# A change to a kernel

A Trainium2 kernel in raw Bass. Each change is traced through the code before it is run; then its result is given, and at the end why.

## The inputs

From the reference program:

~~~python
D_MODEL = 2048
BATCH = 1
SEQ = 256
DEPTH = 2
N_MIXERS = 2
POOL_WINDOWS = (2, 4, 8, 16)
N_POOL_GROUPS = 4
POOL_GROUP_DIM = D_MODEL // N_POOL_GROUPS
ATTN_PATTERNS = ((128, 1), (512, 4), (2048, 16))
N_ATTN_GROUPS = 3
HEAD_DIM = 128
N_SLOTS = 8
GROUP_WIDTH = N_SLOTS * HEAD_DIM
QKV_WIDTH = 3 * N_ATTN_GROUPS * GROUP_WIDTH
BLOCK = 128
N_TOTAL_HEADS = N_ATTN_GROUPS * N_SLOTS
D_FF = 4 * D_MODEL
LN_EPS = 1e-5
DEEPNORM_ALPHA = (2 * DEPTH) ** 0.25
DEEPNORM_BETA = (8 * DEPTH) ** -0.25
N_POOL_LAYERS = (DEPTH + 1) // 2
N_ATTN_LAYERS = DEPTH // 2
DEPTH_2 = 1
MIX_WIDTH = D_MODEL
SSM_WIDTH = MIX_WIDTH // 2
SSM_GROUP = 16
SSM_GROUPS = SSM_WIDTH // SSM_GROUP
SSM_STATE = 64
DT_MIN = 1e-3
DT_MAX = 1e-1
QK_NOPE_DIM = 128
QK_ROPE_DIM = 64
V_HEAD_DIM = 128
MLA_WIDTH = MIX_WIDTH - SSM_WIDTH
MLA_HEADS = MLA_WIDTH // V_HEAD_DIM
Q_LORA_RANK = D_MODEL // 4
KV_LORA_RANK = D_MODEL // 8
ROPE_THETA = 10000.0
Q_BLOCK = 128
CONV_WIDTH = 3
RMS_EPS = 1e-6
def setup_inputs(seed=0):
    out = dict(first_inputs(seed))
    for name, value in second_inputs(seed + 1).items():
        if name != "x":
            out[name + "_2"] = value
    return out
def setup_inputs(seed=0):
    import zlib
    import numpy as np
    out = dict(_drawn_inputs(seed))
    spreads = {}
    factors = {'attn_norm_w_2': 3.322,
     'ssm_lambda_re_2': 200.0,
     'ssm_lambda_im_2': 32.088,
     'ssm_log_dt_2': 35.856,
     'ssm_b_re_2': 44.576,
     'ssm_b_im_2': 45.088,
     'ssm_c_re_2': 44.448,
     'ssm_c_im_2': 44.68,
     'ssm_b_glu_2': 3.357}
    for name, (base, spread) in spreads.items():
        noise = np.random.default_rng([zlib.crc32(name.encode()), seed]).standard_normal(out[name].shape)
        drawn = base * np.exp(spread * noise) if base else spread * noise
        out[name] = __import__('jax').numpy.asarray(drawn.astype(out[name].dtype))
    for name, factor in factors.items():
        out[name] = (out[name] * factor).astype(out[name].dtype)
    return out
~~~

## The kernel

This version passes the check below. Parts that the changes do not touch are left out, as marked.

~~~python
from contextlib import ExitStack
import concourse.bass as bass
from concourse import mybir
F32 = mybir.dt.float32
F32R = mybir.dt.float32r
I32 = mybir.dt.int32
ALU = mybir.AluOpType
ACT = mybir.ActivationFunctionType
AX = mybir.AxisListType
P = 128
T = 256
D = 2048
DT = D // P
# ... lines 14 to 17 left out
CW = 2048
# ... lines 19 to 28 left out
PAD = 16
# ... lines 30 to 33 left out
SCAN_DVE = 12
# ... lines 35 to 66 left out
CONSTS = (("ident", P), ("causal", 384), ("slope", 24), ("twin", P),
          ("count", 4 * PAD), ("freq", 1), ("turns", 1), ("quarter", 1), ("right", 1), ("sign", 1), ("ln_eps", 1), ("rms_eps", 1), ("gated_eps", 1))
# ... lines 69 to 90 left out
X_PARTS = ((0, 2), (2, 4), (4, 8), (8, 12), (12, 16))
W_PARTS = ((0, 0, 1), (0, 1, 2), (0, 2, 3), (0, 3, 4), (1, 0, 2), (1, 2, 4), (2, 0, 2), (2, 2, 4), (3, 0, 2), (3, 2, 4))
ENDS = [n for n, (_, _, j1) in enumerate(W_PARTS) if j1 == 4]
INNER = {n: i for i, n in enumerate(n for n in range(len(W_PARTS)) if n not in ENDS)}
WITH_X = {0: 0, 2: 1, 4: 2, 6: 3, 8: 4}
# ... lines 96 to 112 left out
class Steps:
    def __init__(self, eng, sem):
        self.eng, self.sem, self.n, self.it, self.per = eng, sem, 0, None, 0
# ... lines 116 to 118 left out
    def settle(self):
        if self.it is None:
            self.eng.wait_ge(self.sem, self.n)
        else:
            self.eng.wait_ge(self.sem, self.it * self.per + self.n)
    def enter(self, it, per):
        self.it, self.per, self.start = it, per, self.n
    def leave(self, times):
        assert self.n - self.start == self.per, (self.n - self.start, self.per)
        self.it = None
        self.n = self.start + self.per * times
def build(nc, x_t, x_rows, gain_rows, weights, ssm_compact, ssm_skip, features, consts, dist_table, ssm_lam, positions, out):
    with ExitStack() as ctx:
        def sem(name):
            return ctx.enter_context(nc.semaphore(name))
# ... lines 134 to 170 left out
        x_in = at("x_in", 32, [P, DT, T])
# ... lines 172 to 184 left out
        u_pad = at("u_pad", 48, [P, 4, 4, PAD + T])
        pool_turns = at("pool_turns", 88, [P, 2, 512])
        win_a = at("win_a", 65, [P, 4, PAD + T])
        win_b = at("win_b", 69.25, [P, 4, PAD + T])
# ... lines 189 to 244 left out
        mla_hi = at("mla_hi", 73, [P, 8, T], F32R)
        mla_lo = at("mla_lo", 81, [P, 8, T], F32R)
        ps = ctx.enter_context(nc.psum_tensor("ps", [P, 8, 512], F32))
        drive_dram = nc.dram_tensor("drive_tables", (PAIRS, P, 2 * P), F32, kind="Internal").ap()
        read_dram = nc.dram_tensor("read_tables", (PAIRS, P, 3 * P), F32, kind="Internal").ap()
        def half(bank, h):
            return ps[:, bank, h * T:(h + 1) * T]
        def block_ps(b):
            return ps[:, 2 * b:2 * b + 2, :].rearrange("p b (h t) -> p (b h) t", t=T)
        def wait_used(eng, q, s=SLOTS - 1):
            eng.wait_ge(chunk_used, q * SLOTS + (SLOTS + s + 1))
        def up_quad(q0, g, per):
            return q0 if isinstance(g, int) and g == 0 else g * per + (q0 - 1)
        def m_buf(slot, a, b):
            return m_io[:, slot % 2, a:b, :].rearrange("p a t -> p (a t)")
        def fcol(name, i):
            return feat[:, bass.ds(FEAT[name] + i, 1)]
        def ccol(name, a=0, n=None, rows=P):
            n = dict(CONSTS)[name] - a if n is None else n
            return const[0:rows, CONST[name] + a:CONST[name] + a + n]
        landed = [sem(f"landed{i}") for i in range(SLOTS)]
# ... lines 266 to 272 stand in the diff
        tail_done, tok_var, tok_std, tok_xc, tok_turned, tok_y, x_scaled, row_used = (
            sem(n) for n in ("tail_done", "tok_var", "tok_std", "tok_xc", "tok_turned", "tok_y", "x_scaled", "row_used"))
        rows_landed = {n: sem("rows_landed_" + n) for n in ("mix0", "mlp0", "mix1", "mlp1", "final")}
        rows_biased, rows_squared, first_rstd = sem("rows_biased"), sem("rows_squared"), sem("first_rstd")
        block_free = sem("block_free")
        final_gained, final_rstd, final_scaled = sem("final_gained"), sem("final_rstd"), sem("final_scaled")
        down_free = sem("down_free")
        up_made, up_turned, up_moved = sem("up_made"), sem("up_turned"), sem("up_moved")
        rows_made, rows_staged, rows_turned = sem("rows_made"), sem("rows_staged"), sem("rows_turned")
        hidden_ready, hidden_hi, hidden_lo = sem("hidden_ready"), sem("hidden_hi"), sem("hidden_lo")
        conv_start, conv_done, sig_ready = sem("conv_start"), sem("conv_done"), sem("sig_ready")
        pad_ready, summed, pooled, pooled_hi, pooled_lo = (sem(n) for n in ("pad_ready", "summed", "pooled", "pooled_hi", "pooled_lo"))
        y_hi, y_lo, powers_ready = sem("y_hi"), sem("y_lo"), sem("powers_ready")
        norm_sq, norm_var, norm_std, norm_y, norm_hi, norm_lo = (
            sem(n) for n in ("norm_sq", "norm_var", "norm_std", "norm_y", "norm_hi", "norm_lo"))
        qk_made, qk_turned, qk_moved, v_ready = (sem(n) for n in ("qk_made", "qk_turned", "qk_moved", "v_ready"))
        scores_done, shift_ready, exp_done, prob_ready = sem("scores_done"), sem("shift_ready"), sem("exp_done"), sem("prob_ready")
        turned, turned_copied, head_done, head_hi, head_lo = (sem(n) for n in ("turned", "turned_copied", "head_done", "head_hi", "head_lo"))
        compact_landed, skip_landed, job_ready, job_turned, job_lags, job_copied, lags_copied, inner_ready, reads_stored, drive_stored, inner_stored = (
            sem(n) for n in ("compact_landed", "skip_landed", "job_ready", "job_turned", "job_lags", "job_copied", "lags_copied",
                             "inner_ready", "reads_stored", "drive_stored", "inner_stored"))
# ... lines 294 to 297 left out
            sem(n) for n in ("drive_done", "state_copied", "scan_done", "scan_rest_done", "y_done", "y_ready"))
        x_tail_free, mla_sq, mla_var, mla_root = sem("x_tail_free"), sem("mla_sq"), sem("mla_var"), sem("mla_root")
        ssm_sq, ssm_var, ssm_root, ssm_high, ssm_low, y_other = (sem(n) for n in ("ssm_sq", "ssm_var", "ssm_root", "ssm_high", "ssm_low", "y_other"))
        gelu_ready, gelu_hi_ready, gelu_lo_ready, glu_sig, gated = (
            sem(n) for n in ("gelu_ready", "gelu_hi_ready", "gelu_lo_ready", "glu_sig", "gated"))
        v_made, v_copied = sem("v_made"), sem("v_copied")
        m_q, m_q_copied, m_kv_copied, k_wave_ready, rope_done, rope_ready, m_score, m_shift, m_exp, m_prob, m_turned, m_pt, m_out, m_out_copied = (
            sem(n) for n in ("m_q", "m_q_copied", "m_kv_copied", "k_wave_ready", "rope_done", "rope_ready", "m_score", "m_shift", "m_exp", "m_prob",
                             "m_turned", "m_pt", "m_out", "m_out_copied"))
        act_steps, dve_steps, pool_steps = sem("act_steps"), sem("dve_steps"), sem("pool_steps")
        source = {"q": [(block_free, 2 + BLOCK["proj"] + 3)], "kv": [(block_free, 2 + BLOCK["proj"] + 4)]}
        def norm_tmp(name):
            return {"q": q_tmp, "kv": kv_tmp}[name][:]
        def norm_ps(name):
            return half({"q": 0, "kv": 1}[name], 0)
        def down_ps(nb):
            return ps[:, 4 + 2 * (nb % 2):6 + 2 * (nb % 2), :]
        def fill_bank(kind, nb):
            n = FILL[kind, nb]
            return 0 if n == 5 else 2 if n >= 6 and n % 2 == 0 else 6
        def rows_of(a, nb):
# ... lines 319 to 324 stand in the diff
        def scan_hop(eng, step, tmp, pairs, n, prev, cur, level, m):
            a, b = (tmp[:, i, 0:2 * n * m].rearrange("p (r s b) -> p r s b", r=2, s=n) for i in range(2))
            re = hop[:, level, 0:1, pairs].unsqueeze(3).to_broadcast([P, 2, n, m])
            cross = hop[:, level, 1:3, pairs].unsqueeze(3).to_broadcast([P, 2, n, m])
            step(eng.tensor_tensor(a, prev, re, ALU.mult))
            step(eng.tensor_tensor(b, prev[:, ::-1], cross, ALU.mult))
            step.settle()
            step(eng.tensor_tensor(a, a, b, ALU.add))
            step.settle()
            step(eng.tensor_tensor(cur, cur, a, ALU.add))
            step.settle()
        def scan_steps(eng, step, tmp, first, n, j0, j1):
            pairs = slice(first, first + n)
            sv = scan_view(pairs)
            for j in range(j0, j1):
                scan_hop(eng, step, tmp, pairs, n, sv[:, :, :, j - 1], sv[:, :, :, j], 0, 8)
        def scan_levels(eng, step, tmp, first, n):
            pairs = slice(first, first + n)
            ends = scan_view(pairs)[:, :, :, ROUND - 1]
            for level in range(3):
                d = 1 << level
                scan_hop(eng, step, tmp, pairs, n, ends[:, :, :, 0:8 - d], ends[:, :, :, d:8], 1 + level, 8 - d)
        def scan_carry(eng, step, tmp, first, n):
# ... lines 348 to 350 left out
            for r, (pa, pb, o) in enumerate(((pow_re, pow_im, ALU.subtract), (pow_im, pow_re, ALU.add))):
                tgt = sv[:, r, :, 0:m, 1:8]
                step(eng.tensor_tensor(fa, pa[:, pairs, 0:m].unsqueeze(3).to_broadcast(shape),
                                       sv[:, 0, :, m, 0:m].unsqueeze(2).to_broadcast(shape), ALU.mult))
                step(eng.tensor_tensor(fb, pb[:, pairs, 0:m].unsqueeze(3).to_broadcast(shape),
                                       sv[:, 1, :, m, 0:m].unsqueeze(2).to_broadcast(shape), ALU.mult))
                step.settle()
                step(eng.tensor_tensor(tgt, tgt, fa, ALU.add))
                step.settle()
                step(eng.tensor_tensor(tgt, tgt, fb, o))
                step.settle()
        def scan_shift(eng, step, first, n):
            pairs = slice(first, first + n)
            step(eng.memset(state[:, :, pairs, 0:1], 0.0))
            step(eng.tensor_copy(state[:, :, pairs, 1:8], state[:, :, pairs, 8 * ROUND:8 * ROUND + 7]))
            step.settle()
        def times(eng, step, tmp, re, nim, re0, nim0, f_re, f_im, f_nim):
            for out_, fa, fb in ((re, f_re, f_im), (nim, f_nim, f_re)):
                step(eng.tensor_tensor(out_, re0, fa, ALU.mult))
                step(eng.tensor_tensor(tmp, nim0, fb, ALU.mult))
                step.settle()
                step(eng.tensor_tensor(out_, out_, tmp, ALU.add))
                step.settle()
        def copy_y(op, hf, n, rest, low=None):
            a, k = n // 4, n % 4
            banks, tiles = (slice(4, 6), slice(0, 4)) if hf == 0 else (slice(6, 7), slice(4, 6)) if (rest if low is None else low) else (slice(7, 8), slice(6, 8))
            src = ps[32 * k:32 * k + 32, banks, :].rearrange("p n (c a x) -> p (n c) a x", c=2, a=4)[:, :, a].rearrange(
                "p c (j b) -> p c j b", j=ROUND)
            dst = y_mix[32 * a:32 * a + 32, tiles, :].rearrange("p c (b j k) -> p c k j b", j=ROUND, k=STEP)[:, :, k]
            return op(dst, src, *rest)
        @block.sync
        def _(sp):
            def load(q, s, width=CW):
# ... lines 384 to 400 stand in the diff
                    for s in range(SLOTS):
                        load(q, s, widths[s])
            def load_row(name):
                sp.dma_start(row[name][:], gain_rows[ROWS[name]].partition_broadcast(P)).then_inc(rows_landed[name[:-2]], 16)
            load_quads(1, 2)
            sp.dma_start(const[:], consts).then_inc(const_landed, 16)
            load_quads(2, 3)
            sp.dma_start(feat[:], features).then_inc(feat_landed, 16)
            sp.dma_start(lam[:], ssm_lam).then_inc(lam_landed, 16)
            sp.dma_start(pos_i, positions.partition_broadcast(P)).then_inc(lam_landed, 16)
            sp.dma_start(dist[:].rearrange("p g c -> p (g c)"), dist_table).then_inc(dist_landed, 16)
            sp.dma_start(resid[:], x_rows.rearrange("(a p) c -> p a c", p=P)).then_inc(resid_landed, 16)
            load_quads(3, QUAD["mlp0"] + 2)
            sp.wait_ge(y_lo, 4)
            wait_used(sp, QUAD["pool_group"])
            load_row("mix0_g")
            load_row("mix0_b")
            load_quads(QUAD["mlp0"] + 2, QUAD["attn"] + 2)
            sp.wait_ge(drive_stored, 16 + 16 * JOBS)
            sp.wait_ge(reads_stored, 32 + 32 * JOBS)
            sp.wait_ge(inner_stored, 16 + 16 * JOBS)
            load_row("mlp0_g")
            load_quads(QUAD["attn"] + 2, QUAD["attn"] + 6)
            sp.wait_ge(row_used, 1)
            load_row("mlp0_b")
            load_quads(QUAD["attn"] + 6, QUAD["mlp1"] + 2)
            wait_used(sp, QUAD["attn_out"] + 1)
# ... lines 428 to 432 left out
            def load_drive(b):
                sp.dma_start(drive_tab[:, b % 3], drive_dram[8 * b:8 * b + 8].rearrange("n p c -> p n c")
                             .rearrange("p n (r c) -> p n r c", r=2)).then_inc(drive_landed[b % 3], 16)
            def load_read(hf):
                sp.dma_start(read_tab[:], read_dram[16 * hf:16 * hf + 16].rearrange("n p c -> p n c")
# ... lines 438 to 442 left out
            sp.wait_ge(norm_lo, LO0["attn2"] + 8)
# ... lines 444 to 446 left out
            sp.wait_ge(drive_done, 2)
            load_drive(3)
            load_mixer(10, 15)
            sp.wait_ge(drive_done, 8)
            load_read(0)
            load_mixer(15, 18)
            sp.wait_ge(y_done, 1)
# ... lines 454 to 456 left out
            sp.wait_ge(norm_lo, LO0["ffn2"] + 8)
# ... lines 458 to 460 left out
            for h in range(2):
                c = slice(1024 * h, 1024 * h + 1024)
                sp.wait_ge(tok_y, 2 * h + 2)
                sp.dma_start(ov[:, 0, c], out_rows[:, 0, c]).then_inc(out_landed, 16)
            for nb in (1, 3):
                c = slice(512 * nb, 512 * nb + 512)
                sp.wait_ge(tok_y, 4 + nb // 2 + 1)
                sp.dma_start(ov[:, 1, c], out_rows[:, 1, c]).then_inc(out_landed, 16)
            sp.wait_ge(out_landed, 96)
        @block.scalar
        def _(act):
            step = Steps(act, act_steps)
            def hi1(q, s, width=CW):
                act.wait_ge(landed[s], q * 16 + 16)
                act.wait_ge(chunk_used, q * SLOTS + (s + 1))
                act.activation(whi[:, s, 0:width], raw[:, s, 0:width], ACT.Copy).then_inc(hi_ready, 1)
            def hi4(q, widths=(CW,) * 4):
                for s in range(SLOTS):
                    hi1(q, s, widths[s])
# ... lines 480 to 493 left out
            def norm_high(name, dst_hi):
# ... lines 495 to 498 left out
                for p in range(PIECES[k]):
                    act.wait_ge(norm_y, t0 + p + 1)
                    act.activation(dst_hi[:, p * w:p * w + w, :], y[:, p * w:p * w + w, :], ACT.Copy).then_inc(norm_hi, 1)
# ... lines 502 to 504 left out
            def x_piece(name, y, tt, p):
# ... lines 506 to 510 left out
                for i in range(4):
                    k = 4 * p + i
                    o, turned_x = y[:, p, i, :], ps[:, TURNED_IN[name][tt][p], i * P:i * P + P]
                    if bias is None:
                        ins = act.activation(o, turned_x, ACT.Copy, scale=fcol(gain, g0 + k))
# ... lines 516 to 519 left out
                act.activation(xhi[:, 4 * p:4 * p + 4, tt * P:tt * P + P], y[:, p], ACT.Copy).then_inc(norm_hi, 1)
            def stage(tt):
# ... lines 522 to 525 left out
                act.activation(staged[:, tt, :], ps[:, ROWED_IN["attn2"] + tt, :], ACT.Copy).then_inc(rows_staged, 1)
            def move_up(b, dst, turns, func):
                act.wait_ge(up_turned, b * 2 + 2)
                for i in range(4):
                    for j in range(4):
                        src = turns[32 * i:32 * i + 32].rearrange("p t (k q c) -> p q t k c", q=4, c=32)[:, j]
                        to = dst[32 * j:32 * j + 32].rearrange("p k (t i c) -> p i t k c", t=2, c=32)[:, i]
                        ins = act.activation(to, src, func)
# ... lines 534 to 561 left out
            def table_out(j, last=False):
# ... lines 563 to 572 left out
                for i in range(STEP):
                    rows = slice(32 * i, 32 * i + 32)
                    ins = act.activation(lag_out[rows, :, 32 * i:P], ps[rows, 3, 0:256].rearrange("p (e c) -> p e c", e=2)[:, :, 0:P - 32 * i],
                                         ACT.Copy)
# ... lines 577 to 579 left out
                if last:
                    ins = act.activation(drive_out[:].rearrange("p e r c -> p (e r c)"), ps[:, 2, :], ACT.Copy)
                else:
                    for i in range(4):
                        for k in range(STEP):
                            ins = act.activation(drive_out[32 * k:32 * k + 32, :, :, 32 * i:32 * i + 32].rearrange("p e r c -> p (e r) c"),
                                                 drive_turns[32 * i:32 * i + 32, :, k, :], ACT.Copy)
# ... lines 587 to 592 left out
            def mlp(name, tables=False):
# ... lines 594 to 600 left out
                def split(g, last=False):
# ... lines 602 to 604 left out
                    act.activation(last_hi[:] if last else hid_hi[:], hid[:], ACT.Copy).then_inc(hidden_hi, 1)
                hi4(q0 + 1)
                activate(0)
                split(0)
                with act.Fori(0, n - 2) as g:
                    hi4(g * 2 + (q0 + 2))
# ... lines 611 to 618 left out
                hi4(q0 + 2 * n - 2)
                activate(n - 1)
                split(n - 1, True)
                for s in range(SLOTS):
                    if tables and s == 2:
                        table_out(n - 2)
                    hi1(q0 + 2 * n - 1, s)
                if tables:
                    inner_store(n - 2)
                    row_sqrt(name, 0, "ln_eps")
                    table_out(JOBS - 1, True)
                    inner_store(n - 1)
            def x_high(n):
                k0, k1 = X_PARTS[n]
                act.wait_ge(x_landed[n], 16)
                act.activation(xhi[:, k0:k1, :], x_in[:, k0:k1, :], ACT.Copy).then_inc(x_hi_ready, 1)
            def part_high(n):
                s, j0, j1 = W_PARTS[n]
                c = slice(512 * j0, 512 * j1)
                act.wait_ge(landed[s] if n in ENDS else piece_landed[INNER[n]], 16)
                act.activation(whi[:, s, c], raw[:, s, c], ACT.Copy).then_inc(hi_ready if n in ENDS else piece_hi, 1)
            for n in range(len(W_PARTS)):
# ... lines 641 to 660 stand in the diff
                    wait_used(act, QUAD["pool_group"], g - 3)
                act.activation(pool_hi[g % 3][:], win_a[:, :, PAD:PAD + T] if (4 - g) % 2 else win_b[:, :, PAD:PAD + T],
                               ACT.Copy).then_inc(pooled_hi, 1)
            def mixed_high(g):
                grp = 3 - g
# ... lines 666 to 684 stand in the diff
            hi1(g0, 0)
            hi1(g0, 1)
            pooled_high(2)
# ... lines 688 to 693 stand in the diff
            mixed_high(0)
            mixed_high(1)
            mixed_high(2)
            mixed_high(3)
            act.wait_ge(lam_landed, 32)
            act.activation(par[:, 0, :], lam[:, 2, :], ACT.Exp).then_inc(trig_ready, 1)
            hi4(QUAD["pool_out"] + 1)
            act.wait_ge(angles_ready, 1)
            act.activation(par[:, 1, :], par[:, 1, :], ACT.Exp).then_inc(trig_ready, 1)
            act.wait_ge(angles_ready, 3)
            act.activation(par[:, 2, :], par[:, 2, :], ACT.Sin)
            act.activation(par[:, 3, :], par[:, 3, :], ACT.Sin).then_inc(trig_ready, 1)
            hi4(QUAD["pool_out"] + 2)
            act.wait_ge(angles_ready, 4)
            act.activation(rope_wave[:], rope_wave[:], ACT.Sin, scale=ccol("sign")).then_inc(trig_ready, 1)
            hi4(QUAD["pool_out"] + 3)
            act.wait_ge(const_landed, 16)
            act.wait_ge(feat_landed, 16)
            tail("mix0", "ln_eps", y_x, QUAD["mlp0"])
            mlp("mlp0", True)
            tail("mlp0", "ln_eps", y_x, QUAD["attn"])
            def copy_v(b):
                n, bank = 4 * VALUES[b] % V_SLOTS, 2 * (b % 2)
                wait_used(act, QUAD["attn"] + b)
                act.activation(v_rows[:, n:n + 4].rearrange("p n t d -> p t n d"), ps[:, bank:bank + 2, :].rearrange("p t (n d) -> p t n d", d=HD),
                               ACT.Copy).then_inc(v_ready, 1)
            def move_qk(b):
# ... lines 721 to 726 left out
                for a in range(4):
                    for j in range(4):
                        part = qk_turns[32 * a:32 * a + 32].rearrange("p t (k q c) -> p q t k c", q=4, c=32)[:, j]
                        to = dst[32 * j:32 * j + 32].rearrange("p k (t i c) -> p i t k c", t=2, c=32)[:, a]
                        ins = act.activation(to, part, ACT.Copy)
                ins.then_inc(qk_moved, 1)
            def copy_turned(h):
                act.wait_ge(turned, h + 1)
                act.activation(prob_t[:], ps[:, 4:7, 0:384], ACT.Copy).then_inc(turned_copied, 1)
            def copy_head(h):
                act.wait_ge(head_done, h + 1)
                act.activation(heads_hi[:, bass.ds(h, 1), :].rearrange("p a t -> p (a t)"), half(7, 0), ACT.Copy).then_inc(head_hi, 1)
# ... lines 739 to 821 left out
            for nb in range(4):
                act.activation(row_block(xn, 0, nb), row_block(resid, 0, nb), ACT.Copy, scale=row_rstd[:, 0:1]).then_inc(tok_xc, 1)
# ... lines 824 to 839 left out
            def copy_u(b):
# ... lines 841 to 844 left out
                for a in range(4):
                    for k in range(STEP):
                        src = block_ps(b)[32 * a:32 * a + 32].rearrange("p c (b j k) -> p c k j b", j=ROUND, k=STEP)[:, :, k]
                        dst = u_step[32 * k:32 * k + 32, 16 * b + a:16 * b + 16:4, :].rearrange("p c (j b) -> p c j b", j=ROUND)
                        ins = act.activation(dst, src, ACT.Copy)
                ins.then_inc(block_free, 1)
            def copy_in(b):
                wait_used(act, *PLACE["proj", 4 * b + 3 if b < 3 else 14])
                n = 4 if b == 2 else 3
                act.activation(mix_in[:, 4 * b - 8:4 * b - 8 + n, :], block_ps(b % 2)[:, 0:n, :], ACT.Copy).then_inc(block_free, 1)
            def copy_state(i):
                act.wait_ge(drive_done, i + 1)
                act.activation(state[:, :, 4 * i:4 * i + 4, ROUND:], ps[:, 4 + i % 4, :].rearrange("p (e r c) -> p r e c", e=4, r=2),
                               ACT.Copy).then_inc(state_copied, 1)
            def y_copies(hf, n0, n1, last, func=ACT.Copy):
# ... lines 860 to 896 left out
            def copy_q(h):
                act.wait_ge(m_q, h + 1)
                act.activation(m_buf(h, 0, 1), half(0, 0), ACT.Copy).then_inc(m_q_copied, 1)
            def copy_kv(h):
                wait_used(act, *PLACE["mla", h])
                act.activation(m_buf(h, 2, 3), half(1, 0), ACT.Copy).then_inc(m_kv_copied, 1)
            def copy_v_all(i):
# ... lines 904 to 907 left out
                act.activation(v_all[i][:], ps[:, V_BANKS[i], :], ACT.Copy).then_inc(v_copied, 1)
# ... lines 909 to 914 left out
            def copy_turned_mla(h):
                act.wait_ge(m_turned, h + 1)
                act.activation(m_turned_buf[:, 0:384], ps[:, 3, 0:384], ACT.Copy).then_inc(m_pt, 1)
            def copy_out(h):
                act.wait_ge(m_out, h + 1)
                act.activation(mla_out[:, h, :], half(4, 0), ACT.Copy).then_inc(m_out_copied, 1)
# ... lines 921 to 923 left out
            def gelu_high(hf):
                act.wait_ge(gelu_ready, hf + 1)
                act.wait_ge(y_ready, hf + 1)
                act.activation(gelu_hi[:, 4 * hf:4 * hf + 4, :], y_mix[:, 4 * hf:4 * hf + 4, :], ACT.Copy).then_inc(gelu_hi_ready, 1)
# ... lines 928 to 933 left out
            def gated_high(i):
                act.wait_ge(gated, i + 1)
                for k in range(2 * i, 2 * i + 2):
                    ins = act.activation(ssm_hi[:, k, :], y_mix[:, k, :], ACT.Copy, scale=fcol("ssm_out_norm_w_2", k))
                ins.then_inc(ssm_high, 1)
            def mla_high(h):
# ... lines 940 to 942 left out
                act.activation(mla_hi[:, h, :], mla_out[:, h, :], ACT.Copy, scale=fcol("mla_out_norm_w_2", h)).then_inc(norm_hi, 1)
# ... lines 944 to 1010 left out
            def conv_first(g, half_):
                if not (isinstance(g, int) and g == 0):
                    act.wait_ge(conv_done, g * 2 + (half_ - 1))
                move_up(g * 2 + (UP["ffn"] + half_), up_sum[:, half_], pair_turns[half_], ACT.Copy)
# ... lines 1015 to 1024 left out
            def ffn_split(g, last=False):
# ... lines 1026 to 1028 left out
                act.activation(end_hi[:] if last else hid_hi[:], hid[:], ACT.Copy).then_inc(hidden_hi, 1)
# ... lines 1030 to 1044 left out
            hi4(q0 + 1)
            group(0, q0 + 2)
            with act.Fori(0, n - 2) as g:
                group(g + 1, g * 3 + (q0 + 4))
                hi4(g * 3 + (q0 + 6))
# ... lines 1050 to 1054 left out
            for nb in (0, 2):
                o = row_block(out_rows, 1, nb)
                act.activation(o, o, ACT.Copy, scale=row_rstd[:, 1:2]).then_inc(final_scaled, 1)
# ... lines 1058 to 1062 left out
        def _(dve):
            step = Steps(dve, dve_steps)
            def lo1(q, s, width=CW):
                dve.wait_ge(hi_ready, q * SLOTS + (s + 1))
                dve.tensor_tensor(wlo[:, s, 0:width], raw[:, s, 0:width], whi[:, s, 0:width].bitcast(F32),
                                  ALU.subtract).then_inc(lo_ready, 1)
# ... lines 1069 to 1261 left out
            dve.memset(win_a[:, :, 0:PAD], 0.0)
            dve.memset(win_b[:, :, 0:PAD], 0.0)
            dve.memset(u_pad[:, :, :, 0:PAD].rearrange("p a n t -> p (a n) t"), 0.0).then_inc(pad_ready, 1)
            def op(out_, a, b_, o):
                step(dve.tensor_tensor(out_, a, b_, o))
                step.settle()
# ... lines 1268 to 1282 left out
                ts(out_, out_, right, None, ALU.add)
                ts(out_, out_, 3.1415925, -3.1415925, ALU.min, ALU.max)
            def x_low_first(n):
                k0, k1 = X_PARTS[n]
                dve.wait_ge(x_hi_ready, n + 1)
                dve.tensor_tensor(xlo[:, k0:k1, :], x_in[:, k0:k1, :], xhi[:, k0:k1, :].bitcast(F32), ALU.subtract).then_inc(x_lo_ready, 1)
            def part_low(n):
                s, j0, j1 = W_PARTS[n]
                c = slice(512 * j0, 512 * j1)
                if n in ENDS:
                    dve.wait_ge(hi_ready, s + 1)
                else:
                    dve.wait_ge(piece_hi, INNER[n] + 1)
                dve.tensor_tensor(wlo[:, s, c], raw[:, s, c], whi[:, s, c].bitcast(F32),
                                  ALU.subtract).then_inc(lo_ready if n in ENDS else piece_lo, 1)
            def turn_u(b):
                if b:
                    dve.wait_ge(block_free, 2 + b)
                for tt in range(2):
                    if tt == 0:
                        dve.wait_ge(pool_made, b + 1)
# ... lines 1304 to 1317 stand in the diff
            n_re, den, a_im = (par[:, i, :] for i in (4, 5, 6))
            tmp = par[:, 0, :]
            def first_angles():
                dve.wait_ge(trig_ready, 1)
                op(par[:, 1, :], lr, dt, ALU.mult)
                dve.sem_inc(angles_ready, 1)
                op(par[:, 4, :], li, dt, ALU.mult)
                reduce_angle(par[:, 2, :], par[:, 4, :], par[:, 5, :], 1.0 / TWO_PI, 0.0, 0.0)
                dve.sem_inc(angles_ready, 1)
                reduce_angle(par[:, 3, :], par[:, 4, :], par[:, 5, :], 1.0 / TWO_PI, 0.25, TWO_PI / 4)
                dve.sem_inc(angles_ready, 1)
            def parameters():
                dve.wait_ge(trig_ready, 3)
                op(a_re, par[:, 1, :], par[:, 3, :], ALU.mult)
                op(a_im, par[:, 1, :], par[:, 2, :], ALU.mult)
                step(dve.tensor_scalar(n_re, a_re, 1.0, None, ALU.subtract))
                step.settle()
                op(den, lr, lr, ALU.mult)
                op(tmp, li, li, ALU.mult)
                op(den, den, tmp, ALU.add)
                op(z_re, n_re, lr, ALU.mult)
# ... lines 1339 to 1362 left out
            def pooled_mean(g):
                dve.wait_ge(summed, g + 1)
                res = (win_a if (4 - g) % 2 else win_b)[:, :, PAD:PAD + T]
                dve.scalar_tensor_tensor(out=res, in0=res, scalar=1.0 / POOL_WINDOWS[3 - g], in1=u_pad[:, g, :, PAD:PAD + T],
                                         op0=ALU.mult, op1=ALU.subtract).then_inc(pooled, 1)
            def pooled_low(g):
                dve.wait_ge(pooled_hi, g + 1)
                res = win_a if (4 - g) % 2 else win_b
                dve.tensor_tensor(pool_lo[g % 3][:], res[:, :, PAD:PAD + T], pool_hi[g % 3][:].bitcast(F32),
                                  ALU.subtract).then_inc(pooled_lo, 1)
            def mixed_out(g):
                grp = 3 - g
                b = BLOCK["pool_group"] + g
                wait_used(dve, QUAD["pool_group"], g)
                for nt in range(4):
                    ins = dve.tensor_scalar(u_pad[:, g, nt, PAD:PAD + T], block_ps(b % 2)[:, nt, :],
                                            fcol("pool_scale", 4 * grp + nt), None, ALU.mult)
                ins.then_inc(block_free, 1)
            def mixed_low(g):
                grp = 3 - g
                dve.wait_ge(y_hi, g + 1)
                dve.tensor_tensor(xlo[:, 4 * grp:4 * grp + 4, :], u_pad[:, g, :, PAD:PAD + T],
                                  xhi[:, 4 * grp:4 * grp + 4, :].bitcast(F32), ALU.subtract).then_inc(y_lo, 1)
                lo1(QUAD["pool_out"], g)
            g0 = QUAD["pool_group"]
# ... lines 1388 to 1413 stand in the diff
            mixed_low(1)
            mixed_out(2)
            mixed_low(2)
            mixed_out(3)
            mixed_low(3)
            dve.wait_ge(resid_ready, 2)
            q, u = QUAD["pool_out"], UNITS["pool_out"]
            b_glu = feat[:, FEAT["ssm_b_glu_2"]:FEAT["ssm_b_glu_2"] + 8]
            step(dve.tensor_scalar(b_glu, b_glu, 0.5, None, ALU.mult))
            first_angles()
            for nb in range(3):
                lo4(q + nb + 1)
                if nb == 0:
                    rope_angles()
                    reduce_angle(rope_wave[:], rope_angle, rope_tmp, ccol("turns"), ccol("quarter"), ccol("right"))
                    dve.sem_inc(angles_ready, 1)
                elif nb == 1:
                    parameters()
                    step(dve.memset(c_pow[:, 0, 0, :], 1.0))
                    step(dve.memset(c_pow[:, 2, 0, :], 0.0))
# ... lines 1434 to 1612 left out
            def wave_k():
                dve.wait_ge(trig_ready, 4)
                dve.wait_ge(block_free, 2 + BLOCK["proj"] + 4)
# ... lines 1616 to 1846 left out
                add_half(1, nb, 4 + nb, down_free, base + 4 + nb + 1)
                if nb == 0:
                    finish_first()
                else:
                    gain_last(nb - 1)
            close_stats(1, True)
            gain_last(3)
            dve.wait_ge(final_gained, 4)
            dve.wait_ge(tok_std, TOKEN["final", 1] + 1)
            dve.reciprocal(row_rstd[:, 1:2], row_std[:, 1:2]).then_inc(final_rstd, 1)
            dve.wait_ge(final_rstd, 1)
            for nb in (1, 3):
                o = row_block(out_rows, 1, nb)
                dve.tensor_scalar(o, o, row_rstd[:, 1:2], None, ALU.mult).then_inc(tok_y, 1)
        @block.gpsimd
        def _(pool):
            step = Steps(pool, pool_steps)
            pool.wait_ge(pad_ready, 1)
            pool.wait_ge(const_landed, 16)
            for g in range(4):
# ... lines 1867 to 1872 stand in the diff
                    pool.wait_ge(pooled_lo, min(g, 2))
                n = 0
                while shift < w:
                    dst = bufs[n % 2]
                    step(pool.tensor_tensor(dst[:, :, PAD:PAD + T], src[:, :, PAD:PAD + T],
                                            src[:, :, PAD - shift:PAD - shift + T], ALU.add))
                    step.settle()
                    src, shift, n = dst, shift * 2, n + 1
                assert (src is win_a) == ((4 - g) % 2 == 1)
                head = src[:, :, PAD:2 * PAD]
                pool.tensor_tensor(head, head, ccol("count", PAD * grp, PAD).unsqueeze(1).to_broadcast([P, 4, PAD]),
                                   ALU.mult).then_inc(summed, 1)
            wait_used(pool, QUAD["pool_group"], 2)
            for t in (b_wide, c_wide, b_four):
                step(pool.memset(t[:].rearrange("p e r k c -> p (e r k c)"), 0.0))
            step(pool.memset(lag_out[:].rearrange("p e c -> p (e c)"), 0.0))
            pool.sem_inc(inner_stored, 16)
            pool.sem_inc(drive_stored, 16)
            pool.sem_inc(reads_stored, 32)
            pool.sem_inc(job_copied, 1)
# ... lines 1893 to 1896 left out
            with pool.Fori(0, JOBS) as j:
# ... lines 1898 to 1901 left out
                for e in range(2):
                    tile = bass.ds(j * 2 + e, 1)
                    def product(first, table, n, both, wide):
# ... lines 1905 to 1912 left out
                        for g in range(2):
                            rows = slice(64 * g, 64 * g + 64)
                            step(pool.tensor_tensor(wide[rows, e, :, :, 16 * g:16 * g + 16], a[rows], b[rows], ALU.add))
                            if not both:
                                same = [64, 2, STEP, 16]
                                step(pool.tensor_tensor(b_four[rows, e, :, :, 16 * g:16 * g + 16], a[rows, :, STEP - 1:STEP, :].to_broadcast(same),
                                                        b[rows, :, STEP - 1:STEP, :].to_broadcast(same), ALU.add))
# ... lines 1920 to 1949 left out
            rest = 16 - SCAN_DVE
            for hf in range(2):
                first = 16 * hf + SCAN_DVE
                pool.wait_ge(state_copied, 4 * hf + 4)
                scan_steps(pool, step, rest_tmp, first, rest, 1, ROUND)
                scan_levels(pool, step, rest_tmp, first, rest)
                for s0 in range(0, rest, 2):
                    scan_carry(pool, step, rest_tmp, first + s0, 2)
                scan_shift(pool, step, first, rest)
# ... lines 1959 to 1980 left out
        def _(pe):
            pe.sem_inc(chunk_used, SLOTS)
            pe.sem_inc(block_free, 2)
# ... lines 1984 to 2157 left out
            def mlp(name, other, tables=False):
                q0, h0, n, u0 = QUAD[name], HIDDEN[name], FF // HID, UP[name]
                def rest(g):
# ... lines 2161 to 2176 left out
                with pe.Fori(0, n - 2) as g:
                    rest(g)
                    up_rows(g * 2 + (q0 + 3), 0, g * 2 + (2 * u0 + 4))
                rest(n - 2)
# ... lines 2181 to 2184 left out
            for n, (s, j0, j1) in enumerate(W_PARTS):
                pieces = [(tt, j) for tt in range(2) for j in range(j0, j1)]
                if n in WITH_X:
                    pe.wait_ge(x_hi_ready, WITH_X[n] + 1)
                if n in ENDS:
                    pe.wait_ge(hi_ready, s + 1)
                else:
                    pe.wait_ge(piece_hi, INNER[n] + 1)
                for tt, j in pieces:
                    pe.matmul(ps[:, tt, :], xhi[:, 4 * s + j, tt * P:tt * P + P], whi[:, s, 512 * j:512 * j + 512], start=s + j == 0, stop=False)
                if n in WITH_X:
                    pe.wait_ge(x_lo_ready, WITH_X[n] + 1)
# ... lines 2197 to 2200 left out
                else:
                    pe.wait_ge(piece_lo, INNER[n] + 1)
                for tt, j in pieces:
                    ins = pe.matmul(ps[:, tt, :], xhi[:, 4 * s + j, tt * P:tt * P + P], wlo[:, s, 512 * j:512 * j + 512], start=False, stop=s + j == 6)
                    if tt == 0 and s + j == 6:
                        ins.then_inc(pool_made, 1)
                if n in ENDS:
                    ins.then_inc(chunk_used, 1)
            for b in range(1, 4):
                if b >= 2:
                    pe.wait_ge(pool_turned, 2 * b - 2)
                for s in range(SLOTS):
                    chunk(b, s)
                    for tt in range(2):
                        ins = rows_tile(ps[:, 2 * (b % 2) + tt, :], s, tt, range(4 * s, 4 * s + 4), xhi, xlo, s == 0, s == 3)
                        if tt == 0 and s == 3:
                            ins.then_inc(pool_made, 1)
                    ins.then_inc(chunk_used, 1)
            for g in range(4):
                b = BLOCK["pool_group"] + g
                pe.wait_ge(pooled_lo, g + 1)
                if g < 2:
                    pe.wait_ge(pool_turned, 2 * g + 6)
                else:
                    pe.wait_ge(block_free, b + 1)
# ... lines 2226 to 2245 left out
            pe.wait_ge(block_free, 2 + BLOCK["proj"])
# ... lines 2247 to 2381 left out
            def drive(b):
                pe.wait_ge(block_free, 2 + n0 + b // 2 + 1)
# ... lines 2384 to 2408 left out
            def proj_tile(i):
                if i % 4 == 0:
                    pe.wait_ge(block_free, n0 + i // 4 + 1)
# ... lines 2412 to 2501 left out
            def out_rows_tile(kind, i, tt):
                hi, lo = (ssm_hi, ssm_lo) if kind == "out_ssm" else (mla_hi, mla_lo)
                k0 = 4 * (i % 2)
                return rows_tile(ps[:, fill_bank(kind, i // 2) + tt, :], PLACE[kind, i][1], tt, range(k0, k0 + 4), hi, lo, i % 2 == 0, i % 2 == 1)
# ... lines 2506 to 2591 left out
            pe.wait_ge(block_free, b0 + 1)
# ... lines 2593 to 2599 left out
def shape_constants():
# ... lines 2601 to 2618 left out
    put("count", np.broadcast_to(np.concatenate([w / np.minimum(np.arange(1, PAD + 1), w) for w in POOL_WINDOWS]), (P, 4 * PAD)))
# ... lines 2620 to 2630 left out
def pack_weights(i):
# ... lines 2632 to 2635 left out
    def rows(w):
        return w.reshape(-1, 4, P, w.shape[1] // 512, 512).transpose(0, 3, 2, 1, 4).reshape(-1, P, CW)
    def mlp(up, down):
        u, d = blocks(up).reshape(-1, 4, P, CW), rows(down).reshape(-1, 4, P, CW)
# ... lines 2640 to 2643 left out
    def ffn(up, down):
        u, d = blocks(up).reshape(2, -1, 4, P, CW), rows(down).reshape(-1, 4, P, CW)
# ... lines 2646 to 2653 left out
    parts = [blocks(i["pool_w_in"][0]).reshape(4, 4, P, CW)[::-1].reshape(-1, P, CW),
             np.concatenate([rows(i["pool_w_group"][0, 3 - g]) for g in range(4)]),
# ... lines 2656 to 2673 left out
    chunks = {"proj": np.concatenate([rows(w[:, 0:512]), columns(w[:, 512:1792]), columns(np.concatenate([w[:, 1792:1856], w[:, 1824:1856], w[:, 1792:1824]], axis=1))]), "mla": mla,
# ... lines 2675 to 2678 left out
def pack_ssm(i):
    import numpy as np
    compact, skip = np.zeros((P, PAIRS, 4, 16), np.float32), np.zeros((PAIRS, STEP, 32, STEP, 32), np.float32)
    for n, part in enumerate(("re", "im")):
        b, c = i[f"ssm_b_{part}_2"][0].reshape(PAIRS, P, 16), i[f"ssm_c_{part}_2"][0].transpose(0, 2, 1).reshape(PAIRS, P, 16)
# ... lines 2684 to 2690 left out
def kernel(**inputs):
# ... lines 2692 to 2699 left out
    arrays = {
        "x_t": i["x"][0].T.reshape(4, 4, P, T).transpose(0, 2, 1, 3).reshape(4, P, 4 * T),
# ... lines 2702 to 2720 left out
~~~

## The check

Each version is built for the chip and then run in the instruction-level simulator with its race detector on. The run must end, and the outputs must be finite and agree with the reference within bounds. A version can fail by a data race, a semaphore race, a deadlock, NaN or inf, wrong values, a read of memory that it has not written, or a refusal by the build. The simulator fills memory that was never written with NaN and refuses most reads of bytes that still belong to an earlier tile.

## Change 1, to the kernel above

~~~diff
--- before.py
+++ after.py
@@ -266,7 +266,8 @@
         hi_ready, lo_ready, chunk_used = sem("hi_ready"), sem("lo_ready"), sem("chunk_used")
         x_landed = [sem(f"x_landed{i}") for i in range(len(X_PARTS))]
         piece_landed = [sem(f"piece_landed{i}") for i in range(6)]
-        piece_hi, piece_lo, pool_made, pool_turned = sem("piece_hi"), sem("piece_lo"), sem("pool_made"), sem("pool_turned")
+        piece_hi, piece_lo, pool_made, pool_turned, half_placed = (
+            sem(n) for n in ("piece_hi", "piece_lo", "pool_made", "pool_turned", "half_placed"))
         const_landed, feat_landed, dist_landed, lam_landed, out_landed = sem("const_landed"), sem("feat_landed"), sem("dist_landed"), sem("lam_landed"), sem("out_landed")
         ones_ready = sem("ones_ready")
         x_hi_ready, x_lo_ready, resid_landed, resid_ready = sem("x_hi_ready"), sem("x_lo_ready"), sem("resid_landed"), sem("resid_ready")
@@ -319,6 +320,18 @@
             return a[:, :, 512 * nb:512 * nb + 512]
         def row_block(a, tt, nb):
             return a[:, tt, 512 * nb:512 * nb + 512]
+        def load_x(eng, n):
+            k0, k1 = X_PARTS[n]
+            a, b = (k % 4 * T for k in (k0, k1 - 1))
+            eng.dma_start(x_in[:, k0:k1, :], x_t[k0 // 4, :, a:b + T].rearrange("p (n t) -> p n t", t=T)).then_inc(x_landed[n], 16)
+        def place_squares(op, b, rows, rest):
+            u = u_pad[:, b, :, PAD:PAD + T]
+            for i in rows:
+                for j in range(4):
+                    part = pool_turns[32 * i:32 * i + 32].rearrange("p t (k q c) -> p q t k c", q=4, c=32)[:, j]
+                    to = u[32 * j:32 * j + 32].rearrange("p k (t i c) -> p i t k c", t=2, c=32)[:, i]
+                    ins = op(to, part, *rest)
+            return ins
         block = ctx.enter_context(nc.Block())
         def scan_view(pairs):
             return state[:, :, pairs, ROUND:].rearrange("p r s (j b) -> p r s j b", b=8)
@@ -384,17 +397,18 @@
                 sp.wait_ge(lo_ready, q * SLOTS + (s + 1))
                 sp.dma_start(raw[:, s, 0:width],
                              weights[bass.ds(q * SLOTS + s, 1), :, 0:width].rearrange("a p c -> p (a c)")).then_inc(landed[s], 16)
-            def load_x(n):
-                k0, k1 = X_PARTS[n]
-                a, b = (k % 4 * T for k in (k0, k1 - 1))
-                sp.dma_start(x_in[:, k0:k1, :], x_t[k0 // 4, :, a:b + T].rearrange("p (n t) -> p n t", t=T)).then_inc(x_landed[n], 16)
             def load_part(n):
                 s, j0, j1 = W_PARTS[n]
                 c = slice(512 * j0, 512 * j1)
                 sp.dma_start(raw[:, s, c], weights[s, :, c]).then_inc(landed[s] if n in ENDS else piece_landed[INNER[n]], 16)
-            for n in range(len(W_PARTS)):
+            load_x(sp, 0)
+            load_part(0)
+            load_x(sp, 1)
+            for n in range(1, 4):
+                load_part(n)
+            for n in range(4, len(W_PARTS)):
                 if n in WITH_X:
-                    load_x(WITH_X[n])
+                    load_x(sp, WITH_X[n])
                 load_part(n)
             def load_quads(q0, q1, widths=(CW,) * 4):
                 with sp.Fori(q0, q1) as q:
@@ -641,20 +655,13 @@
                 if n in WITH_X:
                     x_high(WITH_X[n])
                 part_high(n)
-            hi4(1)
             def scale_resid(tt):
                 act.wait_ge(resid_landed, 16)
                 act.mul(resid[:, tt, :], resid[:, tt, :], ALPHA).then_inc(resid_ready, 1)
             act.wait_ge(pad_ready, 1)
             def place_u(b):
                 act.wait_ge(pool_turned, 2 * b + 2)
-                u = u_pad[:, b, :, PAD:PAD + T]
-                for i in range(4):
-                    for j in range(4):
-                        part = pool_turns[32 * i:32 * i + 32].rearrange("p t (k q c) -> p q t k c", q=4, c=32)[:, j]
-                        to = u[32 * j:32 * j + 32].rearrange("p k (t i c) -> p i t k c", t=2, c=32)[:, i]
-                        ins = act.activation(to, part, ACT.Copy)
-                ins.then_inc(block_free, 1)
+                place_squares(act.activation, b, range(2) if b == 3 else range(4), (ACT.Copy,)).then_inc(half_placed if b == 3 else block_free, 1)
             def pooled_high(g):
                 act.wait_ge(pooled, g + 1)
                 if g >= 3:
@@ -666,19 +673,21 @@
                 act.wait_ge(block_free, 2 + BLOCK["pool_group"] + g + 1)
                 act.activation(xhi[:, 4 * grp:4 * grp + 4, :], u_pad[:, g, :, PAD:PAD + T], ACT.Copy).then_inc(y_hi, 1)
                 hi1(QUAD["pool_out"], g)
+            for s in range(3):
+                hi1(1, s)
             place_u(0)
-            hi1(2, 0)
-            hi1(2, 1)
+            hi1(1, 3)
+            for s in range(3):
+                hi1(2, s)
             pooled_high(0)
-            hi1(2, 2)
             hi1(2, 3)
             place_u(1)
-            for tt in range(2):
-                scale_resid(tt)
+            scale_resid(0)
             hi1(3, 0)
             hi1(3, 1)
+            scale_resid(1)
+            hi1(3, 2)
             pooled_high(1)
-            hi1(3, 2)
             hi1(3, 3)
             place_u(2)
             g0 = QUAD["pool_group"]
@@ -688,6 +697,7 @@
             hi1(g0, 2)
             place_u(3)
             hi1(g0, 3)
+            act.wait_ge(half_placed, 1)
             act.wait_ge(block_free, 6)
             load_compact(0)
             pooled_high(3)
@@ -1304,14 +1314,18 @@
                     else:
                         wait_used(dve, b)
                     dve.transpose(pool_turns[:, tt, :], ps[:, 2 * (b % 2) + tt, :]).then_inc(pool_turned, 1)
+                if b == 3:
+                    dve.wait_ge(pool_turned, 8)
+                    place_squares(dve.tensor_copy, b, range(2, 4), ()).then_inc(block_free, 1)
             for n in range(len(W_PARTS)):
                 if n in WITH_X:
                     x_low_first(WITH_X[n])
                 part_low(n)
             lr, li, dt = lam[:, 0, :], lam[:, 1, :], par[:, 0, :]
-            for s in range(3):
-                lo1(1, s)
+            lo1(1, 0)
+            lo1(1, 1)
             turn_u(0)
+            lo1(1, 2)
             lo1(1, 3)
             lo1(2, 0)
             a_re, na_im, z_re, nz_im, z_im = c_pow[:, 0, 1, :], c_pow[:, 2, 1, :], *(z_pow[:, i, STEP - 1, :] for i in range(3))
@@ -1388,26 +1402,26 @@
             lo1(2, 1)
             pooled_mean(0)
             lo1(2, 2)
+            turn_u(1)
             pooled_low(0)
-            turn_u(1)
             lo1(2, 3)
             lo1(3, 0)
             lo1(3, 1)
             pooled_mean(1)
             lo1(3, 2)
+            turn_u(2)
             pooled_low(1)
-            turn_u(2)
             lo1(3, 3)
             lo1(g0, 0)
             lo1(g0, 1)
             pooled_mean(2)
+            pooled_low(2)
             lo1(g0, 2)
-            pooled_low(2)
             turn_u(3)
+            dve.wait_ge(feat_landed, 16)
+            mixed_out(0)
+            pooled_mean(3)
             lo1(g0, 3)
-            dve.wait_ge(feat_landed, 16)
-            pooled_mean(3)
-            mixed_out(0)
             pooled_low(3)
             mixed_low(0)
             mixed_out(1)
@@ -1867,6 +1881,8 @@
                 grp = 3 - g
                 w = POOL_WINDOWS[grp]
                 pool.wait_ge(block_free, 2 + g + 1)
+                if g == 3:
+                    pool.wait_ge(half_placed, 1)
                 src, shift = u_pad[:, g], 1
                 bufs = (win_a, win_b)
                 if g >= 1:
~~~

### Trace

1. The diff, hunk by hunk.
 - A semaphore `half_placed` is added.
 - `load_x(eng, n)` moves to the outer scope. `place_squares(op, b, rows, rest)` copies `pool_turns` into `u_pad[:, b]`.
 - SP issues x part 1 before weight part 1.
 - ACT: `place_u(3)` does rows 0-1 only and increments `half_placed`. The `hi1`, `scale_resid` and `pooled_high` calls are reordered.
 - ACT waits for `half_placed` before `block_free` 6 and `load_compact(0)`.
 - DVE: `turn_u(3)` waits `pool_turned` 8, copies rows 2-3 and increments `block_free`. `turn_u(0)` moves before `lo1(1, 2)`.
 - DVE: `turn_u(1)` and `turn_u(2)` precede `pooled_low`. `pooled_low(2)` precedes `lo1(g0, 2)`. `mixed_out(0)` precedes `pooled_mean(3)` and `lo1(g0, 3)`.
 - Pool waits for `half_placed` at g=3.

2. SP loads. The explicit calls issue x0, w0, x1, w1, w2, w3. The loop from n=4 adds x parts 2, 3, 4 at n = 4, 6, 8. All five x parts and ten weight parts go out once, each x part with its own `x_landed[n]`. ACT's `x_high(1)` still waits `x_landed[1]`. Nothing is lost or doubled.

3. Are the new copies legal and correct? For i=2, j=0 the source is `pool_turns[64:96]`, taken as p q t k c at q=0, shape [32, 2, 4, 32]. The target is `u[0:32]` with (t i c) = 2·4·32 = 256 columns at i=2, also [32, 2, 4, 32]. Both are F32 in SBUF, at 32-partition starts. `tensor_copy` has one input and the two-input DVE instructions before it read both inputs from partition 0, so the two-input quadrant hang of the Trainium skill's VectorE page cannot arise. `rest=()` gives `op(to, part)`; on ACT, `(ACT.Copy,)` gives the old call. ACT writes column slots i=0,1 and DVE writes i=2,3, disjoint bytes whichever runs first.

4. Does DVE read its own transposes too early? The VectorE page says program order does not make a same-engine read-after-write safe. Two increments per block give 8 after b=3, and `dve.wait_ge(pool_turned, 8)` stands ahead of the copies, so that read is ordered. The increment sits on the last of eight copies, and the PSUM page describes the VectorE queue as strict FIFO.

5. Who increments `block_free`, and can a wait be met by the wrong increment? PE starts it at 2; ACT's place 0, 1, 2 bring 3, 4, 5. `turn_u(3)` waits `2 + b` = 5 before any DVE increment, so 6 can come only from the DVE half. `mixed_out(0)`, later on DVE, brings 7. ACT no longer contributes 6, so every reader that took 6 to mean "all of block 3" needs `half_placed` as well. Such readers are:
 - Pool g=3, which waits `2 + g + 1` = 6 and then `half_placed` 1.
 - ACT before `load_compact(0)`, which waits both; ACT's own reads of `pool_turns` are covered even if the compact data lands there.
 - DVE `pooled_mean(3)`, which reads `u_pad[:, 3]` after `summed` 4, itself after Pool's two waits.
 - PE g=2 and g=3, waiting `b + 1` = 7 and 8; they use the value for banks, not for `u_pad`.
 `half_placed` has a single increment, from ACT.

6. Does `pool_turns` get overwritten early? `turn_u(1)` now runs before `pooled_low(0)`, yet waits `block_free` 3, the end of `place_u(0)`. b=2 waits 4 and b=3 waits 5. No transpose outruns the preceding placement.

7. PSUM banks. Block 3 and g=1 use banks 2-3; block 2, g=0 and g=2 use banks 0-1. PE g=0 waits `pool_turned` 6, so block 2 has been read. Moved `mixed_out(0)` reads banks 0-1 after `wait_used(..., 0)`, `chunk_used` at q·4+5. PE g=2 returns to those banks only at `block_free` 7, which that same `mixed_out(0)` supplies. PE g=1 writes banks 2-3 after `pool_turned` 8, when both transposes are complete. No two engines share a bank.

8. Does `mixed_out(0)` overwrite live data? It writes `u_pad[:, 0]`. Pool's reads of it ended before `summed` 1, which `pooled_mean(0)` waited for on DVE, and that mean's own read is covered by `pooled_low(0)`'s wait for `pooled_hi` 1, which ACT gives only after `pooled` 1. `fcol` reads `feat` after the `feat_landed` wait, which moved with it. ACT `mixed_high(0)` reads the result at `block_free` 2+4+1 = 7, taking `BLOCK["pool_group"]` as 4, as PE's g≥2 waits imply.

9. Deadlock, first trips. ACT does hi 1.0-1.2, which need block 0's chunks used. DVE does lo 1.0, 1.1, then `turn_u(0)`, which needs only PE block 0. This gives `pool_turned` 2, then `place_u(0)`, then hi 1.3, so lo 1.2 and 1.3 proceed. ACT issues hi 2.0-2.2 ahead of `pooled_high(0)`. DVE needs 2.0 and 2.1 before `pooled_mean(0)`, whose `summed` 1 comes from `block_free` 3. `turn_u(1)` needs PE chunk 1.3, whose lo is done. `pooled_low(0)` meets `pooled_high(0)`; then 2.3 on both sides.

10. Middle trip. ACT does `place_u(1)`, resid half 0, hi 3.0, 3.1, resid half 1, hi 3.2, `pooled_high(1)`, hi 3.3. The resid DMA is issued before quad 3's loads and after quad 2's, whose waits concern earlier lo work. DVE does 3.0, 3.1, `pooled_mean(1)` (Pool needs `block_free` 4 and `pooled_lo` 1, both given), 3.2, `turn_u(2)` (PE chunk 2.3, lo done), `pooled_low(1)`, 3.3. `hi_ready` and `lo_ready` still count up in chunk order.

11. Last trip. ACT does hi g0.0, g0.1, `pooled_high(2)`, g0.2, `place_u(3)`, g0.3. DVE does g0.0, g0.1, mean 2, low 2, g0.2: matching order. `turn_u(3)` needs PE chunk 3.3, ready since lo 3.3. `mixed_out(0)` waits for PE g=0, which needs `pooled_lo` 1, `pool_turned` 6 and chunk g0.0, all earlier. Mean 3 then needs Pool g=3, which needs DVE's half (already queued) and ACT's half (needs `pool_turned` 8). lo g0.3 has hi g0.3 straight after `place_u(3)`. Low 3 needs `pooled_high(3)`, behind `half_placed`, 6 and `pooled` 4. No cycle appears. The body of `load_compact` is not printed.

12. Window buffers. Final buffers for g=0..3 are `win_b`, `win_a`, `win_b`, `win_a`. Pool g=1 starts after `pooled_lo` 1, g=2 and g=3 after 2. g=3 with w=2 writes only `win_a`, whose last outside reader was `pooled_low(1)`; g=2's use is Pool's own, settled by its steps. `pool_lo[0]` is rewritten by low 3 after `pooled_hi` 4, which ACT gives only after `wait_used` with index 0. `xhi[12:16]` is rewritten after `block_free` 7, hence after PE block 3. All of it holds.

13. Weighing. No fault was found. The riskiest new access is Pool's read of `u_pad[:, 3]`, written by two engines; `pool.wait_ge(half_placed, 1)` beside the wait for 6 closes it. ACT's twin wait before `load_compact(0)` comes second. The forecast is that the version runs through with unchanged values.

Verdict before the run: it passes the check (chance of passing: 92 in 100).

### Result

The version passed the check. It also gave the right result on a Trainium2 chip.

## Why change 1 passed

A near version failed with a semaphore race:

~~~text
SemaphoreRace: DVE (I-3171) increments semaphore 149:block_free from 6 to 7 and is not ordered after Activation (I-755)'s wait for it >= 6, which can be met by Activation (I-749) (incremented it to 6) and also by this update: on hardware the wait may pass after either.
~~~

From that version to this one:

~~~diff
--- before.py
+++ after.py
@@ -662,5 +662,5 @@
             def place_u(b):
                 act.wait_ge(pool_turned, 2 * b + 2)
-                place_squares(act.activation, b, range(2) if b == 3 else range(4), (ACT.Copy,)).then_inc(block_free, 1)
+                place_squares(act.activation, b, range(2) if b == 3 else range(4), (ACT.Copy,)).then_inc(half_placed if b == 3 else block_free, 1)
             def pooled_high(g):
                 act.wait_ge(pooled, g + 1)
@@ -1317,5 +1317,5 @@
                 if b == 3:
                     dve.wait_ge(pool_turned, 8)
-                    place_squares(dve.tensor_copy, b, range(2, 4), ()).then_inc(half_placed, 1)
+                    place_squares(dve.tensor_copy, b, range(2, 4), ()).then_inc(block_free, 1)
             for n in range(len(W_PARTS)):
                 if n in WITH_X:
~~~

The tight place is the count 6 on `block_free`. Block 3's placement is split between ACT and DVE, yet only one half may bring that 6. Here `turn_u(3)` ends in `.then_inc(block_free, 1)` on DVE, and `mixed_out(0)`, next on the same queue to increment it, brings 7. ACT's part goes to `half_placed`. So ACT's `act.wait_ge(block_free, 6)` can be met only once DVE's half is done, and `act.wait_ge(half_placed, 1)` covers ACT's own.

The near version swapped the two targets: ACT incremented `block_free` and DVE incremented `half_placed`. Then ACT (I-749) brought 6 and DVE (I-3171), likely `mixed_out(0)`, brought 7, with nothing ordering DVE's increment after ACT's wait (I-755) or after ACT's increment (I-749). On another schedule DVE's increment could arrive first and be the sixth. The message reports that ambiguity.

The rule, drawn from the message and the pass: an increment that can meet a wait must be the one intended, or be ordered after that wait or after the intended increment. In the passing version DVE's queue, strict FIFO by the Trainium skill's PSUM page, puts 6 before 7.

The trace in hindsight. The forecast was right. Step 5 decided it: it counted 3, 4, 5 from ACT, 6 from DVE's half and 7 from `mixed_out(0)`, and listed the readers of 6. Step 13 ranked Pool's read above ACT's twin wait, although the near version's race was met at ACT's wait. Step 8 inferred `BLOCK["pool_group"]` as 4 from the waits, and step 11 left the body of `load_compact` open. The pass settles the absence of a deadlock in the simulator, and the chip run gave right values.

To carry over. When a placement is split over two engines and a counter is shared with later increments, check which engine brings each awaited value. Have the engine that makes the next increment also make this one, or order the next increment after the wait or after this one, and give the other half its own semaphore with a wait ahead of every reader, its own or one that it comes after.
